# A change to a kernel

A Trainium2 kernel in raw Bass. Each change is traced through the code before it is run; then its result is given, and at the end why.

## The inputs

From the reference program:

~~~python
D_MODEL = 1024
BATCH = 1
SEQ = 256
DEPTH = 2
GRID_W = 64
MEM_LEN = 256
HEAD_DIM = 64
Q_BLOCK = 128
ROPE_THETA = 10000.0
LN_EPS = 1e-5
RMS_EPS = 1e-6
NA_HEADS = 4
NA_ROWS = 8
NA_COLS = 16
GQA_HEADS = 8
GQA_KV_HEADS = 2
GQA_GROUP = GQA_HEADS // GQA_KV_HEADS
MLA_HEADS = 4
MLA_Q_RANK = 256
MLA_KV_RANK = 128
MLA_NOPE = 64
MLA_ROPE = 32
MLA_V = 64
N_BRANCH = 3
A_WIDTH = NA_HEADS * HEAD_DIM
B_WIDTH = GQA_HEADS * HEAD_DIM
C_WIDTH = MLA_HEADS * MLA_V
IN_SPLITS = (A_WIDTH, A_WIDTH, A_WIDTH,
             B_WIDTH, GQA_KV_HEADS * HEAD_DIM, GQA_KV_HEADS * HEAD_DIM,
             MLA_Q_RANK, MLA_KV_RANK, MLA_ROPE,
             N_BRANCH * D_MODEL)
IN_COLS = sum(IN_SPLITS)
MEM_HEADS = 4
MEM_HEAD_DIM = D_MODEL // MEM_HEADS
D_FF = ((8 * D_MODEL // 3 + 127) // 128) * 128
N_EXPERTS = 8
TOP_K = 2
N_DENSE = (DEPTH + 1) // 2
N_MOE = DEPTH // 2
ALPHA = (2 * DEPTH) ** 0.25
BETA = (8 * DEPTH) ** -0.25
ATT_HEADS = D_MODEL // HEAD_DIM
MAX_REACH = 2048
def setup_inputs(seed=0):
    out = dict(first_inputs(seed))
    for name, value in second_inputs(seed + 1).items():
        if name != "x":
            out[name + "_2"] = value
    return out
def setup_inputs(seed=0):
    import zlib
    import numpy as np
    out = dict(_drawn_inputs(seed))
    spreads = {}
    factors = {'na_rpb': 2.83,
     'gqa_q_norm': 8.0,
     'gqa_k_norm': 8.0,
     'mla_q_norm': 4.377,
     'mla_kv_norm': 3.814,
     'ssm_a_re_2': 200.0,
     'ssm_glu_b_2': 8.0,
     'ssm_a_im_2': 30.76,
     'ssm_log_dt_2': 34.648,
     'ssm_b_re_2': 42.792,
     'ssm_b_im_2': 42.856,
     'ssm_c_re_2': 43.44,
     'ssm_c_im_2': 42.568}
    for name, (base, spread) in spreads.items():
        noise = np.random.default_rng([zlib.crc32(name.encode()), seed]).standard_normal(out[name].shape)
        drawn = base * np.exp(spread * noise) if base else spread * noise
        out[name] = jnp.asarray(drawn.astype(out[name].dtype))
    for name, factor in factors.items():
        out[name] = (out[name] * factor).astype(out[name].dtype)
    return out
~~~

## The kernel

This version passes the check below. Parts that the changes do not touch are left out, as marked.

~~~python
import itertools
from contextlib import ExitStack, contextmanager
import numpy as np
import concourse.bass as bass
from concourse import mybir
ALU = mybir.AluOpType
ACT = mybir.ActivationFunctionType
F32 = mybir.dt.float32
U32 = mybir.dt.uint32
AX = mybir.AxisListType
P = 128
T = 256
NT = T // P
D = 1024
KD = D // P
DEPTH = 2
GRID_W = 64
# ... lines 18 to 21 left out
NA_HEADS, NA_COLS = 4, 16
# ... lines 23 to 26 left out
D_FF = ((8 * D // 3 + 127) // 128) * 128
KF = D_FF // P
N_EXPERTS = 8
# ... lines 30 to 33 left out
Z_WIDTHS = [512, 512, 416, 512] + [512] * 6
# ... lines 35 to 43 left out
EVEN_IN, EVEN_OUT = 5120, 1536
# ... lines 45 to 52 left out
SLOT = 4096
NSLOT, ALL_SLOTS = 6, 5
HID_CHUNKS = D_FF // 256
DOWN_GROUPS = [3, 3, 3, 3, 2, 2, 2, 2, 2]
QUAD = 32
N_GROUPS, GROUP, PASSES = 2, 4, 3
LIGHT, FEW = 2 * QUAD, 3 * QUAD
SLOTS, PUT_BLOCKS = 2 * P + 2 * QUAD, 4
PASS_SLOT = (0, 2 * P, P)
PASS_HID = (0, 512, 256)
HID_ROW = 640
# ... lines 64 to 70 stand in the diff
SUM_CHUNKS = (1, 3, 5, 7)
SUM_STEP = 2
UNREAD_CHUNKS = [(0, 9)] + [(1, c) for c in range(2, HID_CHUNKS, 2)]
DOWN_TURNS = (((0, 1, 2),), ((0, 1), (2,)))
C_ID, C_COSB, C_SINB, C_COSC, C_SINC, C_COS2, C_SIN2, C_MASK = 0, 128, 192, 256, 288, 320, 336, 352
C_TIME, C_IOTA8 = 736, 992
# ... lines 77 to 80 left out
def few_slot(first, i):
    return (first + FEW_FIRST + i) % NSLOT
# ... lines 83 to 96 left out
        self.eng, self.sems = eng, sems
# ... lines 98 to 102 left out
    def at(self, name, count):
        return self.sems(name), self.value(name, count)
    def next(self, name, k=1):
        self.seen[name] = self.seen.get(name, 0) + k
        return self.at(name, self.seen[name])
# ... lines 108 to 111 left out
        before = dict(self.seen)
# ... lines 113 to 123 left out
    def __init__(self, name, n, views, filled="banks_filled", uses=0):
        self.name, self.n, self.views, self.filled = name, n, views, filled
        self.next, self.uses = 0, [uses] * n
        self.order = list(range(n))
    def emptied(self, b):
        return f"{self.name}{b}_emptied"
def program(nc, d, out, stop=None):
    ctx = ExitStack()
    with ctx:
        def sb(name, shape, dt=F32):
            return ctx.enter_context(nc.sbuf_tensor(name, shape, dt))
        sem_table = {}
        def sems(name):
# ... lines 137 to 151 stand in the diff
        stats = sb("stats", [P, NT, 2, 6])
        first_columns = sb("first_columns", [P, 2, KD])
# ... lines 154 to 156 left out
        smax = sb("smax", [P, 2, NT])
# ... lines 158 to 164 left out
        gate = sb("gate", [P, NT, N_EXPERTS + 1])
        tmp8 = sb("tmp8", [P, NT, N_EXPERTS])
        chosen = sb("chosen", [P, NT, N_EXPERTS])
        place = sb("place", [P, NT, N_EXPERTS + 1])
        most = sb("most", [P, 1])
        count_key = sb("count_key", [P, N_EXPERTS])
        ranked = sb("ranked", [P, N_EXPERTS])
        order_i = sb("order_i", [P, N_EXPERTS], U32)
        over_second = sb("over_second", [P, NT, N_EXPERTS])
        order_f = sb("order_f", [P, N_EXPERTS])
# ... lines 175 to 182 stand in the diff
        e_min = sb("e_min", [P, 2, 2, NT])
        e_sum = sb("e_sum", [P, 2, 2, NT])
        e_rec = sb("e_rec", [P, 2, 2, NT])
        pool_scale = sb("pool_scale", [P, POOL_W // P])
        headT = att[:, 0:4096]
        yT = att[:, 4096:6144].rearrange("p (k t) -> p k t", t=T)
# ... lines 189 to 230 left out
        few_hid = few_hid_flat.rearrange("p (b n) -> p b n", b=2)
        h_rows = att[:, 0:2048].rearrange("p (t n) -> p t n", t=NT)
        few_T = [[att[:, 2048 + k * SLOTS:2048 + (k + 1) * SLOTS] for k in range(KD)],
# ... lines 234 to 243 left out
        few_silu = head_gain[:, :].rearrange("p (b n) -> p b n", n=256)
# ... lines 245 to 299 left out
        pairs = Banks("pair", 2, pair_mem)
# ... lines 301 to 303 left out
        jobs, tiles_used = {}, [0]
        ended_in = {}
        block = ctx.enter_context(nc.Block())
# ... lines 307 to 312 stand in the diff
            return STAGES.index(stage) < n_stages
        PER_EXPERT = {"all_filled": HID_CHUNKS * 2 + 2, "all_pair0_emptied": 7, "all_pair1_emptied": 6,
                      "all_bank0_emptied": 3, "all_bank1_emptied": 3, "all_bank2_emptied": 3, "all_bank3_emptied": 2,
                      "silu_done": HID_CHUNKS}
        for s in range(ALL_SLOTS):
            PER_EXPERT[f"all{s}_landed"] = 16 * 4
# ... lines 319 to 322 left out
        IN_FEW_STEPS = {"picks_ready": NT * (N_GROUPS - 1), "gated_ready": N_GROUPS - 1, "few_silu_done": N_GROUPS * HID_CHUNKS * PASSES,
                        "last_half_ready": 1, "hidden_turned": N_GROUPS * HID_CHUNKS}
        @block.tensor
        def _(pe):
            L = Line(pe, sems)
# ... lines 328 to 333 stand in the diff
                ins = pe.matmul(o, lhsT, rhs, **flags)
                if slot_owed[0] is not None:
                    ins.then_inc(sems(slot_owed[0]), 1)
                    slot_owed[0] = None
                return ins
# ... lines 339 to 356 left out
            def end_late(ins, name):
                ring, b, _, use = jobs[name]
                filled["banks_filled"] += 1
                jobs[name] = (ring, b, filled["banks_filled"], use)
                end(ins)
            def end(ins, ring=banks):
                ins.then_inc(sems(ring.filled), 1)
            def emptied(name):
                ring, b, _, use = jobs[name]
                return L.at(ring.emptied(b), use)
# ... lines 367 to 390 left out
            def few_fill(loads=1):
                n = few_tiles[0]
                few_tiles[0] += 1
                s = few_slot(tiles_used[0], n)
                few_taken[s] += loads
                pe.wait_ge(*L.at(f"few{s}_landed", 16 * few_taken[s]))
                return s
            def few_pair(shared=False):
                if shared:
                    s = few_fill(2)
                    return [(s, 0), (s, SLOT // 2)]
                return [(few_fill(), 0), (few_fill(), 0)]
# ... lines 403 to 408 left out
            def product(name, lhsT, k_tiles, widths, group):
                tiles = weight_tiles(k_tiles, widths, group)
# ... lines 411 to 429 left out
            def entry(name, tname, src, widths, ready, in_halves=False):
                ahead, tiles, rows = {}, {}, set()
# ... lines 432 to 513 left out
            def heads(name, specs, filler=iter(()), steps=2, before=lambda i: None, behind=lambda i: None):
                n = len(specs)
                for i in range(n + 2):
                    filling[0] = (name, min(i, n - 1))
                    before(i)
                    if i < n:
                        qk, v, width, natural = specs[i]
# ... lines 521 to 537 left out
                    if i >= 2:
                        m = i - 2
                        qk, v, width, natural = specs[m]
# ... lines 541 to 829 left out
            def dense_ffn(name, tname):
                assert tiles_used[0] == first_ffn_tile
                outs, tiles = [], []
# ... lines 833 to 895 left out
            def first_accumulators(name):
                first = begin(pairs, (name, "A"), late=True)
# ... lines 898 to 908 left out
            def seven_rows(name, rows, sums, tokens_of, ready, each_row, last_sum=None):
                early, later = begin(pairs, (name, "A"), late=True), begin(pairs, (name, "B"), late=True)
# ... lines 911 to 1044 left out
            def few_up_pass(g, c, q, o, pair):
                for k in range(KD):
                    if c == 0 and q == 0:
                        pe.wait_ge(*emptied(("few_T", g, k)))
                    for j in range(4):
                        s, at = pair[owner(q, j)]
                        tile = weights[:, s, at + 512 * k:at + 512 * k + 512]
                        out, flow = o[QUAD * j:QUAD * j + QUAD, :], tile
                        if q == 1:
                            out = out[:, 0:256].rearrange("p (a n) -> p a n", a=2)
                            flow = tile.rearrange("p (a h n) -> p a h n", a=2, h=2)[:, :, j // 2, :]
                        ins = mm(out, few_T[g][k][:, quad_columns(q, j)], flow, start=(k == 0), stop=(k == KD - 1))
                        yield k == KD - 1, j, ins
# ... lines 1058 to 1073 left out
            def few_pass(q, steps, pair, name=None):
                (a, _), (b, _) = pair
                for last, j, ins in steps:
                    if last and a != b and (q, j) in ((1, 2), (2, 1)):
                        ins.then_inc(sems(f"few{a}_used"), 1)
                if name:
                    end_late(ins, name)
                if q and name:
# ... lines 1082 to 1095 stand in the diff
                        few_gather(1, c - 1)
                    if q == 1 and (g, c) == (0, PUT_CHUNK):
# ... lines 1098 to 1108 left out
            def few_down(g, passes):
# ... lines 1110 to 1114 left out
                for n, nk in enumerate(few_steps(g, passes)):
                    final = k0 + nk == KF
                    pe.wait_ge(*L.at("hidden_turned", HID_CHUNKS * g + (k0 + nk + 1) // 2))
                    for q in passes:
                        if q != 1:
                            pair = few_pair(shared=nk * D < SLOT)
# ... lines 1121 to 1179 left out
            def moe():
# ... lines 1181 to 1189 left out
                mm(o[:, 0:8], upper, chosen[:, 0, :], start=True, stop=True)
                mm(o[:, 8:16], ones, chosen[:, 0, :], start=True, stop=False)
# ... lines 1192 to 1201 stand in the diff
                after, L.seen = L.seen, seen
                with pe.Else():
                    for s in range(ALL_SLOTS):
                        pe.sem_inc(sems(f"all{s}_used"), 1)
                    for ring, used in zip((pairs, banks), uses):
                        for i in range(ring.n):
                            pe.wait_ge(*L.at(ring.emptied(i), used[i]))
# ... lines 1209 to 1212 left out
                    for s in range(NSLOT):
                        pe.sem_inc(sems(f"few{s}_used"), few_uses(tiles_used[0], s))
# ... lines 1215 to 1218 left out
            def ffn(l):
                if l == 0:
                    dense_ffn(("ffn", 0), ("hT", "ffn", l))
                else:
                    pe.wait_ge(*L.next("router_landed", 16))
                    o = begin(pairs, ("router", l), late=True)
                    for t in range(NT):
# ... lines 1226 to 1228 left out
                        for k in range(KD):
                            if k % 4 == 0:
                                pe.wait_ge(*emptied((("hT", "ffn", l), t, k // 4)))
# ... lines 1232 to 1235 left out
            def even():
# ... lines 1237 to 1387 left out
                tiles = []
# ... lines 1389 to 1408 left out
            def odd():
# ... lines 1410 to 1431 left out
                for c in range(2):
                    both, third = begin(pairs, ("do", c), late=True), begin(banks, ("do", c, "third"), late=True)
                    first, second, last = both[:, 0, :], both[:, 1, :], begin(banks, ("do", c, "last"), late=True)
# ... lines 1435 to 1490 left out
        def consumer(L):
            def filled(name):
                return L.at(jobs[name][0].filled, jobs[name][2])
            def bank(name):
                ring, b, _, _ = jobs[name]
                return ring.views[b], sems(ring.emptied(b))
            def emptied(name):
                ring, b, _, use = jobs[name]
                return L.at(ring.emptied(b), use)
            return filled, bank, emptied
# ... lines 1501 to 1503 left out
        def _(ve):
            L = Line(ve, sems)
            filled, bank, emptied = consumer(L)
            norms = [0]
            def link(ins):
                ins.then_inc(sems("vector_step"), 1)
                ve.wait_ge(*L.next("vector_step"))
# ... lines 1511 to 1532 left out
            def norm_slot():
                s = norms[0] % 2
                norms[0] += 1
                ve.wait_ge(*L.next(f"norm_par{s}_landed", 16))
                return norm_par[:, s, 0, :], norm_par[:, s, 1, :]
# ... lines 1538 to 1559 left out
                      .then_inc(sems("normed"), 1)
                else:
                    ve.scalar_tensor_tensor(h[:, t, :], h[:, t, :], rstd[:, t, 0:1], b, ALU.mult, ALU.add)\
                      .then_inc(sems("normed"), 1)
# ... lines 1564 to 1574 left out
                      .then_inc(sems("normed"), 1)
# ... lines 1576 to 1591 left out
                                        ALU.mult, ALU.mult).then_inc(sems("normed"), 1)
# ... lines 1593 to 1614 left out
            def mixer(l):
# ... lines 1616 to 1826 left out
                rows = hT[:, :, :].rearrange("p (r x) t -> p r x t", x=2)
# ... lines 1828 to 1852 left out
            def cross(l):
                memory = big_flat[:, 0:2048].rearrange("p (t n) -> p t n", t=NT)
                base = (first_ffn_tile + HID_CHUNKS + len(FEW_DOWN) if l else 0) + first_mem_tile
# ... lines 1856 to 1900 left out
                weight_sums(base + 6, xo_sums, 3)
                for m in range(1, MEM_HEADS):
                    store((name, "value", m), m)
# ... lines 1904 to 1909 stand in the diff
                ve.wait_ge(*emptied(("router", 1)))
                for t in range(NT):
                    ins = ve.max(top[:, t, :], logit[:, t, :])
                link(ins)
                for t in range(NT):
                    ins = ve.tensor_scalar(over_second[:, t, :], logit[:, t, :], top[:, t, 1:2], None, ALU.is_ge)
# ... lines 1916 to 1931 left out
                link(ve.memset(gate[:, :, 8:9], 0.0))
                ve.wait_ge(*filled(("counts",)))
                o, free = bank(("counts",))
# ... lines 1935 to 1941 stand in the diff
                ve.wait_ge(*filled(("places",)))
# ... lines 1943 to 1949 stand in the diff
                ranked_columns(place, rank_place)
                ve.wait_ge(*L.next("count_ready"))
# ... lines 1952 to 1969 left out
            def picks(g):
                for t in range(NT):
                    at = rank_place[:, t, :].rearrange("p (x g y) -> p g x y", x=2, g=2)[:, g, :, :]
                    first, third = pick[:, t, 0:2 * P], pick[:, t, 2 * P:SLOTS]
# ... lines 1974 to 1977 left out
                    ve.tensor_tensor(third.rearrange("p (y n) -> p y n", y=2),
                                     bc(const[:, C_TIME + 1 + LIGHT:C_TIME + 1 + FEW], 1, [P, 2, QUAD]),
                                     bc(at[:, 0, :], 2, [P, 2, QUAD]), ALU.is_equal).then_inc(sems("picks_ready"), 1)
                ve.wait_ge(*L.next("picks_ready", NT))
            def gated_picks(g):
                for t in range(NT):
# ... lines 1984 to 1988 left out
                    for copy_of in range(2):
                        own = 2 * P + (P + LIGHT) * copy_of
                        other = 2 * P + LIGHT + LIGHT * copy_of
                        o = gated[g][:, t, own:own + LIGHT].rearrange("p (y n) -> p y n", y=2)
                        ve.memset(gated[g][:, t, other:other + LIGHT], 0.0)
# ... lines 1994 to 2009 stand in the diff
                        ins = ve.transpose(dst, src)
                return ins
            def few_gathered(g, k):
                copy(("few_T", g, k), few_T[g][k], lambda o: o[:, 0:SLOTS])
# ... lines 2014 to 2016 left out
            def few_group(g):
                if g == 0:
                    few_put(0)
                    ve.wait_ge(*emptied(("few_put", 0)))
                    picks(1)
# ... lines 2022 to 2035 stand in the diff
                        if q == 1 and g == 0 and 1 <= c <= KD:
                            few_gathered(1, c - 1)
# ... lines 2038 to 2045 left out
                else:
# ... lines 2047 to 2052 left out
                    ve.tensor_copy(few_y[2][:, 512:D], o[:, 1, :]).then_inc(free, 1)
# ... lines 2054 to 2234 left out
            def rows_added_in_turn(name, par, alpha, halves=False):
                k5, k1 = d_kept
                early, early_free = bank((name, "A"))
# ... lines 2238 to 2268 left out
            def rows_added(name, par, alpha=1.0):
# ... lines 2270 to 2278 left out
                first, second = bank((name, "A"))[0], bank((name, "B"))[0]
# ... lines 2280 to 2306 left out
            def ffn(l):
                if l == 0:
                    ve.wait_ge(*filled((("hT", "ffn", l), 1, 1)))
# ... lines 2310 to 2317 stand in the diff
                            ve.wait_ge(*L.next("norm_par1_landed", 16))
                        pre_row(t, norm_par[:, 1, 0, :])
                    moe(row)
                    row(1)
                    norms[0] += 1
# ... lines 2323 to 2622 left out
        def _(act):
# ... lines 2624 to 2672 left out
            def rows(name, roots=1):
# ... lines 2674 to 2682 left out
            def crossed_chunk(name, c):
# ... lines 2684 to 2687 left out
                def gate(t, ready):
# ... lines 2689 to 2727 left out
            def mixer(l):
# ... lines 2729 to 2747 left out
                def keep(x, label):
                    gate = ("g", l, x)
# ... lines 2750 to 2851 left out
            for l in range(DEPTH):
# ... lines 2853 to 2871 left out
                if on(f"ffn{l}"):
# ... lines 2873 to 2877 left out
                    else:
# ... lines 2879 to 2881 left out
                        largest = act.value_load(most_i[0:1, 0:1], min_val=0, max_val=2 * KEY * T)
                        with act.If(largest > KEY * FEW):
                            with L.loop(N_EXPERTS, PER_EXPERT):
                                ffn_body(("ffn", l))
                        with act.Else():
                            for g in range(N_GROUPS):
                                for c in range(HID_CHUNKS):
# ... lines 2889 to 2896 stand in the diff
                act.wait_ge(*L.next("biases_set"))
                time = const[:, C_TIME:C_TIME + T]
                def turns(b):
# ... lines 2900 to 2904 left out
                    act.activation(S, C, ACT.Identity, bias=bias_values[:, 0:1]).then_inc(sems("turns_ready"), 1)
# ... lines 2906 to 2924 left out
                for t in range(NT):
                    row_root(t)
                    act.wait_ge(*L.at("normed", NT * 6 + 1 + 2 * t))
# ... lines 2928 to 2957 left out
                for f in range(4):
                    ins = act.activation(e_sig[:, f, :], o[:, f // 2, f % 2 * T:(f % 2 + 1) * T], ACT.Sigmoid,
                                         bias=ssm_cols[:, 1, f:f + 1])
# ... lines 2961 to 2984 left out
            if on("odd"):
                def opened(c):
                    g = odd_T[:, 4 * c:4 * c + 4, :]
                    act.activation(g, g, ACT.Silu).then_inc(sems("pool_gates_open"), 1)
                tiles = [("dz", 2), ("dz", 3)] + [("dgT", c) for c in range(4)]
                for i, name in enumerate(tiles):
                    if i:
                        act.wait_ge(*emptied(tiles[i - 1]))
# ... lines 2993 to 2995 left out
                act.wait_ge(*emptied(tiles[-1]))
# ... lines 2997 to 3010 left out
                act.activation(rstd[:, 1, 0:1], rstd[:, 1, 2:3], ACT.Sqrt, scale=1.0 / D, bias=rstd[:, 1, 1:2])\
                   .then_inc(sems("root_ready"), 1)
        @block.gpsimd
# ... lines 3014 to 3026 stand in the diff
                    gp.wait_ge(*L.at("rows_embedded", 1))
                    gp.wait_ge(*L.at("normed", NT * (n - 1) + (n == 8)))
                gp.dma_start(norm_par[:, n % 2, :, :].rearrange("p a n -> p (a n)"),
                             d["norms"][n:n + 1, :].to_broadcast([P, 2 * D])).then_inc(sems(f"norm_par{n % 2}_landed"), 16)
            gp.wait_ge(*L.next("const_landed", 16))
            gp.dma_start(router_w[:, :, :], d["router"].rearrange("p (k n) -> p k n", n=N_EXPERTS))\
              .then_inc(sems("router_landed"), 16)
            gp.dma_start(ssm_par[:, :, :], d["ssm_par"].rearrange("p (c j) -> p c j", c=3))\
              .then_inc(sems("ssm_par_landed"), 16)
            for l in range(DEPTH):
                if on(f"mix{l}"):
                    if l:
                        gp.wait_ge(*L.at("normed", NT * 2))
# ... lines 3040 to 3047 stand in the diff
                        for hh in range(2):
                            gp.dma_start(bias[:, hh, :, :], d["bias"][l, 2 * m + hh].rearrange("p (t k) -> p t k", t=NT))\
                              .then_inc(sems(f"bias{hh}_landed"), 16)
                if on(f"mem{l}"):
# ... lines 3052 to 3068 stand in the diff
                    gp.wait_ge(*L.next("pool_step"))
                def rotate(t):
                    for name in ("eq", "ek"):
                        for c in range(2):
                            gp.wait_ge(*emptied((name, c, t)))
# ... lines 3074 to 3083 left out
                    gp.tensor_tensor(x2, x2, t2, ALU.add).then_inc(sems("e_rotated"), 1)
                    gp.wait_ge(*L.next("e_rotated"))
                for b in range(SSM_TILES // 2):
                    S, C = sinT[:, b % 2, :, :], cosT[:, b % 2, :, :]
                    gp.wait_ge(*L.next("scans_ready"))
                    if b >= 2:
                        gp.wait_ge(*L.next("states_used"))
                    gp.tensor_tensor(ta, C, scanned[:, 1, :, :], ALU.mult)
                    gp.tensor_tensor(tb, S, scanned[:, 0, :, :], ALU.mult).then_inc(sems("pool_step"), 1)
                    gp.wait_ge(*L.next("pool_step"))
                    gp.tensor_tensor(ssm_state[b % 2][:, 1, :, :], ta, tb, ALU.add).then_inc(sems("im_ready"), 1)
                    gp.wait_ge(*L.next("im_ready"))
                    if b in (5, 6):
                        rotate(b - 5)
            if on("odd"):
# ... lines 3099 to 3108 stand in the diff
                i = n[0]
                n[0] += 1
                s = i % NSLOT
                if s in lent:
                    sp.wait_ge(*L.at(f"few{s}_used", lent.pop(s)))
                into(s, i // NSLOT, src, width)
            def load_all(i, src, width):
                s = i % ALL_SLOTS
                sp.wait_ge(*L.at(f"all{s}_used", i // ALL_SLOTS + 1))
                sp.dma_start(weights[:, s, 0:width], src).then_inc(sems(f"all{s}_landed"), 16)
            def into(s, before, src, width):
                if before:
                    sp.wait_ge(*L.at(f"slot{s}_used", before))
                sp.dma_start(weights[:, s, 0:width], src).then_inc(sems(f"slot{s}_landed"), 16)
# ... lines 3123 to 3132 left out
            def few_loads(first):
                taken = [0] * NSLOT
                fill = 0
                for g in range(N_GROUPS):
                    mine = [2 * g, 2 * g + 1, 4 + 2 * g, 5 + 2 * g]
                    parts = [("moe_up", 4096 * c, 4096, pair) for c in range(HID_CHUNKS) for pair in range(2)]
                    for passes in DOWN_TURNS[g]:
                        steps = few_steps(g, passes)
# ... lines 3141 to 3150 stand in the diff
                                if taken[s]:
                                    sp.wait_ge(*L.at(f"few{s}_used", taken[s]))
                                else:
                                    sp.wait_ge(*L.at(f"slot{s}_used", sum(j % NSLOT == s for j in range(first))))
                            sp.dma_start(weights[:, s, into:into + width], src).then_inc(sems(f"few{s}_landed"), 16)
                            if width == SLOT or into:
# ... lines 3157 to 3159 left out
            def token_row(t):
                sp.dma_start(h[:, t, :], d["x"][t * P:(t + 1) * P, :]).then_inc(sems(f"x{t}_landed"), 16)
            half = KD // 2 * Z_WIDTHS[0]
            token_row(0)
            sp.dma_start(const[:, C_ID:C_ID + P], d["const"][:, C_ID:C_ID + P]).then_inc(sems("ident_landed"), 16)
            sp.dma_start(weights[:, 0, 0:half], d["w_in"][0][:, 0:half]).then_inc(sems("half_tile_landed"), 16)
# ... lines 3166 to 3168 left out
            sp.dma_start(weights[:, 0, half:2 * half], d["w_in"][0][:, half:2 * half]).then_inc(sems("slot0_landed"), 16)
            n[0] += 1
            for l in range(DEPTH):
                if on(f"mix{l}"):
                    parts = weight_tiles(KD, Z_WIDTHS, KD)
                    for c, _, nk, w, off in parts[:4]:
                        if (l, c) != (0, 0):
                            load(d["w_in"][l][:, off:off + nk * w], nk * w)
                        if (l, c) == (0, 1):
                            sp.dma_start(const[:, P:C_END], d["const"][:, P:C_END]).then_inc(sems("const_landed"), 16)
# ... lines 3179 to 3192 left out
                if on(f"ffn{l}"):
                    if l == 0:
                        for src, width in expert(d["ffn_up"][0], d["ffn_down"][0], FEW_DOWN):
# ... lines 3196 to 3201 stand in the diff
                        sp.wait_ge(*L.next("count_ready"))
                        largest = sp.value_load(most_i[0:1, 0:1], min_val=0, max_val=2 * KEY * T)
# ... lines 3204 to 3209 stand in the diff
                                for i, (src, width) in enumerate(expert(up, down, DOWN_GROUPS)):
                                    load_all(i, src, width)
                        with sp.Else():
                            for _ in loads:
                                pass
                        lent.update((s, few_uses(first, s)) for s in range(NSLOT))
# ... lines 3216 to 3230 left out
            rows = out.rearrange("a (t p) n -> p (a t) n", p=P)
            parts = ((0, 0, D), (1, 0, D // 2), (1, D // 2, D))
            for t, a, z in parts:
                sp.wait_ge(*L.next("rows_done"))
                sp.dma_start(rows[:, t, a:z], h[:, t, a:z]).then_inc(sems("out_stored"), 16)
            sp.wait_ge(sems("out_stored"), 16 * len(parts))
# ... lines 3237 to 3239 left out
    out, at = np.empty((P, k // P * n), w.dtype), 0
    starts = [sum(widths[:c]) for c in range(len(widths))]
    for c, k0, nk, width, off in weight_tiles(k // P, widths, group):
# ... lines 3243 to 3249 left out
def _window_index():
    rows = T // GRID_W
    r, c = np.arange(T) // GRID_W, np.arange(T) % GRID_W
    first = np.clip(c - NA_COLS // 2, 0, GRID_W - NA_COLS)
# ... lines 3254 to 3269 left out
    for at, rot in ((C_COSB, HD), (C_COSC, ROPE_C)):
# ... lines 3271 to 3296 left out
def _layout(i):
# ... lines 3298 to 3301 left out
    norms = [(a["emb_ln_g"], a["emb_ln_b"])]
# ... lines 3303 to 3369 left out
~~~

## The check

Each version is built for the chip and then run in the instruction-level simulator with its race detector on. The run must end, and the outputs must be finite and agree with the reference within bounds. A version can fail by a data race, a semaphore race, a deadlock, NaN or inf, wrong values, a read of memory that it has not written, or a refusal by the build. The simulator fills memory that was never written with NaN and refuses most reads of bytes that still belong to an earlier tile.

## Change 1, to the kernel above

~~~diff
--- before.py
+++ after.py
@@ -64,7 +64,9 @@
 KEY = 8
 FEW_DOWN = [4, 4, 4, 4, 4, 2]
 LAST_DOWN = [4, 4, 4, 4, 2, 2, 2]
-FEW_FILLS = N_GROUPS * (GROUP * (HID_CHUNKS + len(FEW_DOWN) - 1) + 2)
+EARLY = 2
+EARLY_AT = 2048
+FEW_FILLS = N_GROUPS * (GROUP * (HID_CHUNKS + len(FEW_DOWN) - 1) + 2) - EARLY
 FEW_FIRST = -FEW_FILLS % NSLOT
 FEW_AHEAD = GROUP
 PUT_CHUNK = HID_CHUNKS - 1
@@ -137,15 +139,20 @@
             if name not in sem_table:
                 sem_table[name] = ctx.enter_context(nc.semaphore(name))
             return sem_table[name]
-        weights = sb("weights", [P, NSLOT, SLOT])
+        big_at = NSLOT * SLOT
+        after_big = big_at + NT * EVEN_IN
+        bias_at = after_big + 2048 + 1024 + 1024
+        tiles = sb("tiles", [P, bias_at + 2048 + SLOT])
+        weights = tiles[:, 0:big_at].rearrange("p (s n) -> p s n", n=SLOT)
+        big_flat = tiles[:, big_at:after_big]
+        hT = tiles[:, after_big:after_big + 2048].rearrange("p (k t) -> p k t", t=T)
+        prob, probT, bias = [tiles[:, at:at + 1024].rearrange("p (b t n) -> p b t n", b=2, t=NT)
+                             for at in (after_big + 2048, after_big + 3072, bias_at)]
+        gate_tokens = tiles[:, bias_at + 1024:bias_at + 2048]
+        norm_par = tiles[:, bias_at + 2048:bias_at + 2048 + SLOT].rearrange("p (s a n) -> p s a n", s=2, a=2)
+        early_at = [bias_at, big_at + EARLY_AT]
         h = sb("h", [P, NT, D])
-        hT = sb("hT", [P, KD, T])
-        big_flat = sb("big", [P, NT * EVEN_IN])
         att = sb("att", [P, 6144])
-        prob = sb("prob", [P, 2, NT, T])
-        probT = sb("probT", [P, 2, NT, T])
-        bias = sb("bias", [P, 2, NT, T])
-        norm_par = sb("norm_par", [P, 2, 2, D])
         head_gain = sb("head_gain", [P, 1024])
         const = sb("const", [P, C_END])
         k_rope = sb("k_rope", [P, NT, ROPE_C])
@@ -175,8 +182,9 @@
         rank_place = sb("rank_place", [P, NT, N_EXPERTS])
         rank_gate = sb("rank_gate", [P, NT, N_EXPERTS])
         bias_values = sb("bias_values", [P, 3])
-        gate_tokens = sb("gate_tokens", [P, 1024])
-        most_i = sb("most_i", [P, 1], mybir.dt.int32)
+        moe_i = sb("moe_i", [P, 4], mybir.dt.int32)
+        most_i, where_i, other_i = moe_i[:, 0:1], moe_i[:, 1:3], moe_i[:, 3:4]
+        class_key, first_bonus = gate[:, 0, 0:N_EXPERTS], gate[:, 1, 0:N_EXPERTS]
         ssm_par = sb("ssm_par", [P, 3, SSM_TILES])
         ssm_s = sb("ssm_s", [P, 16, SSM_TILES])
         ssm_cols = sb("ssm_cols", [P, 2, 4])
@@ -307,6 +315,7 @@
         first_mem_tile = len(Z_WIDTHS) + 2 + 3 + 2
         first_ffn_tile = first_mem_tile + 4 + 4
         first_odd_tile = first_ffn_tile + HID_CHUNKS + len(FEW_DOWN) + len(Z_WIDTHS) + 2 + 3 + 2 + 4 + 4 + 8 + 1 + 2 + 2 + 2
+        first_moe_tile = first_ffn_tile + HID_CHUNKS + len(FEW_DOWN) + len(Z_WIDTHS) + 2 + 3 + 2 + 8
         STAGES = ["emb", "mix0", "mem0", "ffn0", "mix1", "mem1", "ffn1", "even", "odd"]
         n_stages = len(STAGES) if stop is None else STAGES.index(stop) + 1
         def on(stage):
@@ -328,6 +337,7 @@
             filled = {"banks_filled": 0, "all_filled": 0}
             few_tiles, few_taken = [0], [0] * NSLOT
             all_tiles = [0]
+            first_at = []
             slot_owed = [None]
             filling = [None]
             def mm(o, lhsT, rhs, **flags):
@@ -1082,14 +1092,41 @@
                     slot_owed[0] = f"few{b}_used"
                 elif q:
                     ins.then_inc(sems(f"few{b}_used"), 1)
+            def first_expert_rows(c, k, where):
+                base = few_slot(tiles_used[0], 3 * c + 1) * SLOT + 512 * k
+                return tiles[:, base:base + early_at[0] - few_slot(tiles_used[0], 1) * SLOT + 512][:, bass.ds(where, 512)]
+            def few_early_pass(c, q, o, s, other):
+                w = QUAD if q == 1 else 2 * QUAD
+                for k in range(KD):
+                    if c == 0 and q == 0:
+                        pe.wait_ge(*emptied(("few_T", 0, k)))
+                    for x in range(2):
+                        tile = weights[:, s, 512 * k:512 * k + 512] if x else first_expert_rows(c, k, first_at[q // 2])
+                        at = PASS_SLOT[q] + w * x
+                        ins = mm(o[w * x:w * x + w, :], few_T[0][k][:, at:at + w], tile, start=(k == 0), stop=(k == KD - 1))
+                        if (q, k, x) == (2, KD - 1, 0):
+                            ins.then_inc(sems(f"few{other}_used"), 1)
+                end_late(ins, ("few_up", 0, c, q))
+                if q:
+                    slot_owed[0] = f"few{s}_used"
             def few_up(g, c):
-                pair = few_pair()
+                early = g == 0 and c < EARLY
+                if early:
+                    pe.wait_ge(*L.at(f"early{c}_landed", 16))
+                    mine, other = few_fill(), few_fill()
+                else:
+                    pair = few_pair()
                 for q in range(PASSES):
-                    if q == 2:
+                    if q == 2 and early:
+                        mine = few_fill()
+                    elif q == 2:
                         pair = few_pair()
                     name = ("few_up", g, c, q)
                     o = begin(banks, name, late=True)
-                    few_pass(q, few_up_pass(g, c, q, o, pair), pair, name)
+                    if early:
+                        few_early_pass(c, q, o, mine, other)
+                    else:
+                        few_pass(q, few_up_pass(g, c, q, o, pair), pair, name)
                     if q == 0 and (g, c) == (0, 0):
                         few_put(0)
                     if q == 1 and g == 0 and 1 <= c <= KD:
@@ -1192,10 +1229,15 @@
                 end(mm(o[:, 8:16], upper, chosen[:, 1, :], start=False, stop=True))
                 unread_products(6)
                 largest = few_gather_all(0)
+                assert early_at[0] - early_at[1] == SLOT * (few_slot(tiles_used[0], 1) - few_slot(tiles_used[0], 4))
                 start = counts()
                 seen, uses = dict(L.seen), [list(ring.uses) for ring in (pairs, banks)]
                 pairs.next = banks.next = 0
                 with pe.If(largest <= KEY * FEW):
+                    pe.wait_ge(*L.next("where_ready"))
+                    for i in range(2):
+                        first_at.append(pe.value_load(where_i[0:1, i:i + 1], min_val=0, max_val=early_at[0]
+                                                      - few_slot(tiles_used[0], 1) * SLOT))
                     few_group(0)
                     few_group(1)
                     few_last_sums_ended()
@@ -1904,6 +1946,9 @@
                 rows_added_in_turn(("xo", l), norm_slot(), ALPHA, True)
             def route():
                 ve.memset(ones, 1.0)
+                link(ve.tensor_scalar(first_bonus, const[:, C_IOTA8:C_IOTA8 + 8], 0.0, 0.5, ALU.is_equal, ALU.mult))
+                ve.scalar_tensor_tensor(first_bonus, const[:, C_IOTA8:C_IOTA8 + 8], -1.0 / 16, first_bonus,
+                                        ALU.mult, ALU.add)
                 ve.wait_ge(*filled(("router", 1)))
                 o, free = bank(("router", 1))
                 ve.tensor_copy(logit[:, :, :], o[:, 0, 0:NT * 8].rearrange("p (t n) -> p t n", t=NT)).then_inc(free, 1)
@@ -1935,7 +1980,12 @@
                 ve.scalar_tensor_tensor(count_key[:, :], o[:, 0:8], float(KEY), iota8, ALU.mult, ALU.subtract).then_inc(free, 1)
                 ve.wait_ge(*emptied(("counts",)))
                 link(ve.max(ranked[:, :], count_key[:, :]))
-                ve.max_index(order_i[:, :], ranked[:, :], count_key[:, :]).then_inc(sems("order_ready"), 1)
+                link(ve.scalar_tensor_tensor(class_key, count_key[:, :], ranked[:, 3:4], first_bonus,
+                                             ALU.is_ge, ALU.add))
+                link(ve.max(order_f[:, :], class_key))
+                ve.max_index(order_i[:, :], order_f[:, :], class_key).then_inc(sems("order_ready"), 1)
+                ve.wait_ge(*L.next("order_ready"))
+                ve.tensor_tensor(other_i[:, :], order_i[:, 0:1], order_i[:, 4:5], ALU.add).then_inc(sems("other_ready"), 1)
                 link(ve.tensor_scalar(most[:, :], ranked[:, 4:5], float(KEY * (FEW - LIGHT)), ranked[:, 0:1], ALU.add, ALU.max))
                 ve.tensor_copy(most_i[:, :], most[:, :]).then_inc(sems("count_ready"), 1)
                 ve.wait_ge(*L.next("chosen_ready"))
@@ -1943,7 +1993,6 @@
                 o, free = bank(("places",))
                 ve.tensor_tensor(place[:, :, 0:8], o[:, 0:16].rearrange("p (t n) -> p t n", t=NT), chosen[:, :, :],
                                  ALU.mult).then_inc(free, 1)
-                ve.wait_ge(*L.next("order_ready"))
                 link(ve.tensor_copy(order_f[:, :], order_i[:, :]))
                 link(ve.tensor_tensor(by_rank[:, :, :], bc(order_f[:, :], 2, [P, 8, 8]), bc(iota8, 1, [P, 8, 8]), ALU.is_equal))
                 ve.wait_ge(*emptied(("places",)))
@@ -1994,16 +2043,17 @@
                         ins = ve.tensor_tensor(o, third, bc(at[:, 0, :], 2, [P, 2, QUAD]), ALU.mult)
                 ins.then_inc(sems("gated_ready"), 1)
                 L.passed("gated_ready")
-            def few_turned(c, q):
-                for j in range(4):
+            def few_turned(c, q, early=False):
+                for j in range(2 if early else 4):
                     rows = slice(QUAD * j, QUAD * j + QUAD)
                     for r in range(4):
-                        if q == 1:
+                        if q == 1 and not early:
                             cols = slice(PASS_HID[q] + QUAD * r, PASS_HID[q] + QUAD * r + QUAD)
                             at = (2 * c + j // 2) * SLOTS + PASS_SLOT[q] + QUAD * (j % 2)
                             src, dst = few_hid[rows, c % 2, cols], few_hidT[QUAD * r:QUAD * r + QUAD, at:at + QUAD]
                         else:
-                            src = few_hid[rows, c % 2, PASS_HID[q]:PASS_HID[q] + 2 * P]\
+                            at = PASS_HID[2 if early else q]
+                            src = few_hid[rows, c % 2, at:at + 2 * P]\
                                 .rearrange("p (a r n) -> p a r n", a=2, r=4)[:, :, r, :]
                             dst = few_hidT[QUAD * r:QUAD * r + QUAD, 2 * c * SLOTS:2 * (c + 1) * SLOTS]\
                                 .rearrange("p (a n) -> p a n", a=2)[:, :, PASS_SLOT[q] + QUAD * j:PASS_SLOT[q] + QUAD * j + QUAD]
@@ -2022,14 +2072,17 @@
                     gated_picks(1)
                 for c in range(HID_CHUNKS):
                     for q in range(PASSES):
-                        w = P if q == 1 else 2 * P
+                        early = q == 1 and g == 0 and c < EARLY
+                        w, rows, at = (2 * P, 2 * QUAD, PASS_HID[2]) if early else (P if q == 1 else 2 * P, P, PASS_HID[q])
                         ve.wait_ge(*L.next("few_silu_done"))
                         ve.wait_ge(*filled(("few_up", g, c, q)))
                         o, free = bank(("few_up", g, c, q))
-                        ve.tensor_tensor(few_hid[:, c % 2, PASS_HID[q]:PASS_HID[q] + w],
-                                         few_silu[:, (PASSES * c + q) % 4, 0:w], o[:, w:2 * w], ALU.mult).then_inc(free, 1)
+                        ve.tensor_tensor(few_hid[0:rows, c % 2, at:at + w], few_silu[0:rows, (PASSES * c + q) % 4, 0:w],
+                                         o[0:rows, w:2 * w], ALU.mult).then_inc(free, 1)
                         ve.wait_ge(*emptied(("few_up", g, c, q)))
-                        ins = few_turned(c, q)
+                        ins = few_turned(c, q, early)
+                        if early:
+                            link(ins)
                         if q == PASSES - 1:
                             ins.then_inc(sems("hidden_turned"), 1)
                             L.passed("hidden_turned")
@@ -2310,8 +2363,11 @@
                     link(ve.tensor_scalar(h[:, :, :], h[:, :, :], ALPHA, None, ALU.mult))
                     dense_ffn(("ffn", 0))
                 else:
-                    after = norm_slot()
+                    after = [norm_par[:, norms[0] % 2, i, :] for i in range(2)]
+                    norms[0] += 1
                     def row(t, between=lambda: None):
+                        if t == 0:
+                            ve.wait_ge(*L.next("norm_par0_landed", 16))
                         row_norm(t, *after)
                         between()
                         if t == 0:
@@ -2889,8 +2945,9 @@
                                     for q in range(PASSES):
                                         act.wait_ge(*filled(("few_up", g, c, q)))
                                         o, _ = bank(("few_up", g, c, q))
-                                        w = P if q == 1 else 2 * P
-                                        act.activation(few_silu[:, (PASSES * c + q) % 4, 0:w], o[:, 0:w], ACT.Silu)\
+                                        early = q == 1 and g == 0 and c < EARLY
+                                        w, used = (2 * P, 2 * QUAD) if early else (P if q == 1 else 2 * P, P)
+                                        act.activation(few_silu[0:used, (PASSES * c + q) % 4, 0:w], o[0:used, 0:w], ACT.Silu)\
                                            .then_inc(sems("few_silu_done"), 1)
             if on("even"):
                 tau = ssm_s[:, 4, :]
@@ -3014,13 +3071,20 @@
         def _(gp):
             L = Line(gp, sems)
             filled, bank, emptied = consumer(L)
-            norms = [0]
             gp.memset(bias_values[:, 0:1], ROUND)
             gp.memset(bias_values[:, 2:3], RMS_EPS)
             gp.memset(bias_values[:, 1:2], TURN / 4).then_inc(sems("biases_set"), 1)
-            def norm_params():
-                n = norms[0]
-                norms[0] += 1
+            def first_expert_at():
+                span = float(early_at[0] - few_slot(first_moe_tile, 1) * SLOT)
+                gp.wait_ge(*L.next("order_ready"))
+                gp.tensor_copy(smax[:, 0, 0:1], order_i[:, 0:1]).then_inc(sems("pool_step"), 1)
+                gp.wait_ge(*L.next("pool_step"))
+                gp.tensor_scalar(smax[:, 1, 0:1], smax[:, 0, 0:1], 0.0, span, ALU.is_equal, ALU.mult)
+                gp.tensor_scalar(smax[:, 1, 1:2], smax[:, 0, 0:1], 0.0, span, ALU.is_gt, ALU.mult)\
+                  .then_inc(sems("pool_step"), 1)
+                gp.wait_ge(*L.next("pool_step"))
+                gp.tensor_copy(where_i[:, :], smax[:, 1, :]).then_inc(sems("where_ready"), 1)
+            def norm_params(n):
                 if n >= 10:
                     gp.wait_ge(*L.at("row_summed", NT))
                 elif n >= 2:
@@ -3040,8 +3104,8 @@
                     gp.dma_start(head_gain[:, :], d["head_gain"][l:l + 1, :].to_broadcast([P, 1024]))\
                       .then_inc(sems("head_gain_landed"), 16)
                     if l == 0:
-                        norm_params()
-                        norm_params()
+                        norm_params(0)
+                        norm_params(1)
                     for m in range(PAIRS_A):
                         if m or l:
                             gp.wait_ge(*emptied((("m", l - (m == 0)), "score", (m - 1) % PAIRS_A)))
@@ -3052,17 +3116,22 @@
                     gp.wait_ge(*L.at("merged", 4 * (l + 1)))
                     gp.dma_start(big_flat[:, 0:2048].rearrange("p (t n) -> p t n", t=NT),
                                  d["mem"].rearrange("(t p) n -> p t n", p=P)).then_inc(sems("mem_landed"), 16)
-                    norm_params()
-                    norm_params()
+                    norm_params(5 if l else 2)
+                    if l == 0:
+                        norm_params(3)
                 if on(f"ffn{l}"):
-                    norm_params()
+                    norm_params(7 if l else 4)
+                    if l:
+                        first_expert_at()
+                        gp.wait_ge(*filled(("few_up", 0, 0, PASSES - 1)))
+                        norm_params(6)
             if on("even"):
                 gp.wait_ge(*L.at("normed", NT * 6 + 1))
                 gp.dma_start(att[:, 2048:4096], d["ssm_w"]).then_inc(sems("ssm_w_landed"), 16)
                 gp.dma_start(ssm_cols[:, :, :], d["ssm_vec"].rearrange("p (c k) -> p c k", c=2))\
                   .then_inc(sems("ssm_vec_landed"), 16)
-                norm_params()
-                norm_params()
+                norm_params(8)
+                norm_params(9)
                 ta, tb = pool_tmp
                 def stepped(ins):
                     ins.then_inc(sems("pool_step"), 1)
@@ -3099,10 +3168,11 @@
                 gp.wait_ge(*L.at("row_summed", NT))
                 gp.dma_start(att[:, 4096:6144], d["window"]).then_inc(sems("window_landed"), 16)
                 gp.dma_start(pool_scale[:, :], d["pool_scale"]).then_inc(sems("pool_scale_landed"), 16)
-                norm_params()
+                norm_params(10)
         @block.sync
         def _(sp):
             L = Line(sp, sems)
+            filled, bank, emptied = consumer(L)
             n = [0]
             lent = {}
             def load(src, width):
@@ -3141,10 +3211,14 @@
                         parts += [("moe_down", D * sum(steps[:n]), D * nk, pair) for n, nk in enumerate(steps)
                                   for pair in range(2) if 2 * pair in passes]
                     for name, at, width, pair in parts:
-                        for x in (2 * pair, 2 * pair + 1):
-                            if name == "moe_up" and at == 0:
+                        early = g == 0 and name == "moe_up" and at < EARLY * SLOT
+                        for x in ((1, 0), (3,))[pair] if early else (2 * pair, 2 * pair + 1):
+                            if name == "moe_up" and at == (EARLY * SLOT if g == 0 and x in (0, 2) else 0):
                                 mine[x] = sp.value_load(order_i[0:1, mine[x]:mine[x] + 1], min_val=0, max_val=N_EXPERTS - 1)
-                            src = d[name][bass.ds(mine[x], 1)].rearrange("e p n -> p (e n)")[:, at:at + width]
+                            if early and (at, x) == (0, 0):
+                                sp.wait_ge(*L.next("other_ready"))
+                                other = sp.value_load(other_i[0:1, 0:1], min_val=0, max_val=N_EXPERTS - 1)
+                            src = d[name][bass.ds(other if early and x == 0 else mine[x], 1)].rearrange("e p n -> p (e n)")[:, at:at + width]
                             s = few_slot(first, fill)
                             into = SLOT // 2 if width < SLOT and x % 2 else 0
                             if into == 0:
@@ -3196,6 +3270,13 @@
                             load(src, width)
                     else:
                         first = n[0]
+                        assert first == first_moe_tile
+                        sp.wait_ge(*L.at("normed", NT * 5))
+                        sp.dma_start(tiles[:, early_at[0]:early_at[0] + SLOT], d["moe_up"][0][:, 0:SLOT])\
+                          .then_inc(sems("early0_landed"), 16)
+                        sp.wait_ge(*filled((("xo", l), 5)))
+                        sp.dma_start(tiles[:, early_at[1]:early_at[1] + SLOT], d["moe_up"][0][:, SLOT:2 * SLOT])\
+                          .then_inc(sems("early1_landed"), 16)
                         sp.wait_ge(*L.next("order_ready"))
                         loads = few_loads(first)
                         ahead = [next(loads) for _ in range(FEW_AHEAD)]
@@ -3204,6 +3285,8 @@
                         with sp.If(largest > KEY * FEW):
                             for s in ahead:
                                 sp.wait_ge(*L.at(f"few{s}_landed", 16))
+                            for i in range(EARLY):
+                                sp.wait_ge(*L.at(f"early{i}_landed", 16))
                             with L.loop(N_EXPERTS, PER_EXPERT) as ex:
                                 up = d["moe_up"][bass.ds(ex, 1)].rearrange("e p n -> p (e n)")
                                 down = d["moe_down"][bass.ds(ex, 1)].rearrange("e p n -> p (e n)")
~~~

### Trace

1. Hunks in order.
- Constants: `EARLY`, `EARLY_AT` and `FEW_FILLS - EARLY`, which also moves `FEW_FIRST`.
- Allocation: one `tiles` buffer replaces weights, big, hT, prob, probT, bias, gate_tokens and norm_par. `moe_i` has 4 columns. `class_key` and `first_bonus` alias `gate`.
- `first_moe_tile` and `first_at` are added.
- PE: `first_expert_rows`, `few_early_pass`, a new `few_up`, an assert, a wait on `where_ready` and two register loads.
- VE: `first_bonus`, `class_key`, a new order, `other_i`, a moved wait on `order_ready`, the early form of `few_turned`, a changed norm wait.
- ACT: partial rows for early q=1.
- GpSimd: explicit norm numbers, `first_expert_at`, delayed norm 6.
- SP: early fill order, `other`, two early DMAs, waits in the `If`.

2. Sizes. Old columns: 24576+2048+10240+1024+1024+1024+4096+1024 = 45056. New: `bias_at` = 24576+10240+4096 = 38912, and +2048+4096 = 45056. Growth is three int32 columns, 12 bytes. `norm_par` starts at 40960, so its slot 0 is 40960 to 43008. Early 0 covers 38912 to 43008: bias, gate_tokens and exactly norm slot 0. Early 1 is 26624 to 30720, which is big columns 2048 to 6144.

3. Slot numbers. `D_FF` = 2816, `HID_CHUNKS` = 11. `FEW_FILLS` = 132-2 = 130 and `FEW_FIRST` = 2. `first_ffn_tile` = 17+8 = 25; `first_moe_tile` = 25+17+10+2+3+2+8 = 67. The value base in `cross` gives 42+17 = 59, plus 8 = 67, so the SP assert agrees. `few_slot(67,i)` = (3+i)%6: slots 3,4,5,0,1,2. The PE assert: 38912-26624 = 12288, and 4096*(4-1) = 12288. The last fill, 129, takes slot 0, and normal tile 67 takes slot 1, so the ring continues correctly.

4. Dynamic read. For c=0, base = 16384+512k; `where` is 0 or 38912-16384 = 22528, giving slot 4 or 38912+512k. For c=1, base = 4096+512k, giving slot 1 or 26624+512k. The slice is 23040 wide, so 22528+512 ends exactly at its end. Contents: `moe_up[0]` columns 0:4096 and 4096:8192 match chunks 0 and 1.

5. Does expert 0 always sit at rank 0 or 4? `class_key` is 1-i/16 for the four largest counts and -i/16 for the rest, with +0.5 for expert 0. Heavy minimum is 1-7/16 = 0.5625; light expert 0 has 0.5, above all other light ones (at most -0.0625). Heavy expert 0 has 1.5. Expert 0 therefore has rank 0 or 4, all values are distinct, and the four heavy ones stay first. `other_i` = order[0]+order[4]; one term is 0, so the sum is the other expert. Limits use `ranked`, still sorted by count, so the class split is sound.

6. Does the VE chain hold? `ve.max(ranked)`, `class_key` and `ve.max(order_f)` are each linked. `max_index` increments `order_ready`, VE waits, then reads `order_i` for `other_i`. The later `tensor_copy(order_f, order_i)` overwrites `order_f` after that wait, so the removed wait is replaced by an earlier one. `first_bonus` is linked between its two writes, and later links precede its reader.

7. Does something overwrite `gate[:, 1, 0:8]` between its write and `class_key`, or does `class_key` destroy real gates? The visible write there is `ve.memset(gate[:, :, 8:9], 0.0)`, column 8 only. The lines computing gates are left out (1916 to 1931 or 1952 to 1969). VE waits for `chosen_ready` only after `count_ready`, which fits gates being made afterwards, but it does not prove it. This stays a residual risk.

8. `first_expert_at`. GpSimd waits for `order_ready`, copies order[0] to `smax[:, 0, 0:1]`, waits on `pool_step`, and writes (==0)*22528 and (>0)*22528. It waits again, then casts to `where_i` and raises `where_ready`. If order[0]=0, rank 0 reads early and rank 4 reads `other`; otherwise the reverse. All operands are SBUF, as the Trainium skill's GPSIMD page requires, and each core reads its own partitions. The second `pool_step` covers two consecutive instructions; each core handles them in turn, and both lie before the increment.

9. SP fills. c=0: x=1 into slot 3, x=0 (`other`) into slot 4, x=3 into slot 5. c=1: slots 0, 1, 2 in the same order. At c=2, `at` = 8192 = `EARLY*SLOT`, so `mine[0]` and `mine[2]` are then loaded from `order_i` before use. For group 1 all four load at `at` = 0. Fill total for group 0's up part is 6+36 = 42 against 44, matching `- EARLY`. `other_ready` is waited for in the four fills ahead of the `If`.

10. PE releases. c=0: q=0 releases nothing; q=1 sets `slot_owed` for slot 3, paid by the first matmul of q=2. At (2,7,0) slot 4 is released on its last possible reader. After q=2 slot 5 is owed and paid by the next matmul. c=1 does slots 0, 1, 2 likewise. Fill 6 waits `few3_used` ≥ 1 and fill 7 waits `few4_used` ≥ 1; both arrive in c=0. Fill 8 waits slot 5, paid no later than c=1 q=0. Fill 11 waits slot 2, paid at c=2 q=0. No cycle. The Trainium skill's TensorE page has matmuls complete in program order, so an increment on a later one covers its predecessors.

11. Matmul shapes. q=0 and q=2: 64 columns at `PASS_SLOT[q]+64x` into rows 64x. q=1: 32 columns at 256+32x into rows 32x. Output is 512 fp32, one bank. Each `start` at k=0 clears only the quadrants written, per the Trainium skill's PSUM page, and x=0 and x=1 occupy different quadrants. `first_at[q//2]` is rank 0 for q=0,1 and rank 4 for q=2. x=1 uses rank 1 and rank 5, matching `mine`.

12. Early q=1 on ACT and VE. ACT writes `few_silu[0:64, .., 0:256]`; VE multiplies with `o[0:64, 256:512]` into `few_hid[0:64, c%2, 256:512]`. Rows 64 to 127 were not written and are not read. Transposes for j=0,1 go to token columns 256+32j of both hidden blocks, where the old form puts expert `j%2`. q=2 then overwrites the same `few_hid` columns: is the earlier transpose finished? `if early: link(ins)` closes it.

13. Early 0 overwrite. Norm 4 uses slot 0, and `normed` ≥ 10 means norms 0 to 4 are done; mixer 1, the reader of bias, precedes norm 4. Norm 6 is loaded only after `filled(("few_up", 0, 0, 2))`, the last reader of early 0, and VE waits `norm_par0_landed` at row 0. Norm 5 and norm 7 use slot 1. Norm 7 is issued before GpSimd blocks, so no cycle appears. Other readers of `gate_tokens` are in left-out lines.

14. Early 1 overwrite. SP waits `filled((("xo", l), 5))`, with `consumer(L)` now defined in that block. `memory` occupies big columns 0:2048 only; the users of 2048:6144, and MoE views there, are left out. PE waits `early1_landed` before c=1.

15. Fallback branch. SP waits both early semaphores before its loop. GpSimd's wait on a few-path count relies on the tail of PE's `Else`, left out. The name `tiles` is rebound only as locals of other functions in the printed lines.

16. Weighing. No printed line yields a fault. The riskiest access is the register-addressed moving operand into the early regions, closed by `early{c}_landed`, `where_ready` and the delayed norm 6. Remaining doubt lies in the aliases of `gate` and of big columns 2048:6144. The forecast is a pass.

Verdict before the run: it passes the check (chance of passing: 77 in 100).

### Result

The version passed the check.

## Why change 1 passed

A near version read memory that it had not written, or went out of bounds:

~~~text
RuntimeError: Attempt to read data for sbuf tensor tiles_49 (id: 14) accessed memory that's potentially conflicting with
  - weights (line 136, 
~~~

From that version to this one:

~~~diff
--- before.py
+++ after.py
@@ -140,16 +140,15 @@
                 sem_table[name] = ctx.enter_context(nc.semaphore(name))
             return sem_table[name]
-        tiles_at = -(-nc.sbuf_base // 32) * 32
-        weights = sb("weights", [P, NSLOT, SLOT])
-        big_flat = sb("big", [P, NT * EVEN_IN])
-        hT = sb("hT", [P, KD, T])
-        prob = sb("prob", [P, 2, NT, T])
-        probT = sb("probT", [P, 2, NT, T])
-        bias = sb("bias", [P, 2, NT, T])
-        gate_tokens = sb("gate_tokens", [P, 1024])
-        norm_par = sb("norm_par", [P, 2, 2, D])
         big_at = NSLOT * SLOT
-        bias_at = big_at + NT * EVEN_IN + 2048 + 1024 + 1024
-        tiles = nc.alloc_sbuf_tensor_at("tiles", [P, bias_at + SLOT], F32, offset=tiles_at)
+        after_big = big_at + NT * EVEN_IN
+        bias_at = after_big + 2048 + 1024 + 1024
+        tiles = sb("tiles", [P, bias_at + 2048 + SLOT])
+        weights = tiles[:, 0:big_at].rearrange("p (s n) -> p s n", n=SLOT)
+        big_flat = tiles[:, big_at:after_big]
+        hT = tiles[:, after_big:after_big + 2048].rearrange("p (k t) -> p k t", t=T)
+        prob, probT, bias = [tiles[:, at:at + 1024].rearrange("p (b t n) -> p b t n", b=2, t=NT)
+                             for at in (after_big + 2048, after_big + 3072, bias_at)]
+        gate_tokens = tiles[:, bias_at + 1024:bias_at + 2048]
+        norm_par = tiles[:, bias_at + 2048:bias_at + 2048 + SLOT].rearrange("p (s a n) -> p s a n", s=2, a=2)
         early_at = [bias_at, big_at + EARLY_AT]
         h = sb("h", [P, NT, D])
@@ -2083,4 +2082,6 @@
                         ve.wait_ge(*emptied(("few_up", g, c, q)))
                         ins = few_turned(c, q, early)
+                        if early:
+                            link(ins)
                         if q == PASSES - 1:
                             ins.then_inc(sems("hidden_turned"), 1)
~~~

The easiest place to break was the moving operand of `first_expert_rows`. One register, `where`, takes it either to a weight slot (16384 + 512k for chunk 0, 4096 + 512k for chunk 1) or to an early copy (38912 + 512k, 26624 + 512k). Both targets must therefore lie inside one tensor. Here they do: `tiles = sb("tiles", [P, bias_at + 2048 + SLOT])` owns all 45056 columns, and `weights`, `big_flat`, `bias`, `gate_tokens` and `norm_par` are views of it.

The near version allocated `weights`, `big`, `bias` and the rest separately, then laid a second tensor over them with `alloc_sbuf_tensor_at`. Its message refuses a read through `tiles_49` of bytes that conflict with `weights`. The reading instruction is not named; likely it is this matmul operand. The repair also adds `if early: link(ins)`, which orders the early q=1 transposes before q=2 rewrites the same `few_hid` columns (step 12); the message does not report that hazard. The deciding rule, that bytes are read under the tensor that they still belong to, comes from the message and the check's text, not from a skill page.

The contents are kept right by `early{c}_landed`, by `where_ready`, and by `norm_params(6)` coming only after `filled(("few_up", 0, 0, PASSES - 1))`, since early copy 0 covers norm slot 0 (40960 to 43008). What either version does on a chip is not run.

The trace in hindsight. The forecast was right. Steps 2 and 4 decided it: they place every range inside the single `tiles` tensor and end the dynamic slice exactly at 22528 + 512 = 23040. Step 13 closes the overlap with norm slot 0. The trace never states the ownership rule that the near version broke, so it reached the safe layout by bounds alone. Steps 7, 13, 14 and 15 leaned on left-out lines (writers of `gate`, readers of `gate_tokens`, users of big columns 2048:6144, the tail of PE's `Else`). The pass settles the doubts on `gate` and the big columns for the tested inputs in the simulator; the `Else` branch is settled only if a run took it, which is not shown.

To carry over. When a register offset lets one operand reach several buffers, check that all of them are views of one allocated tensor, because this simulator refuses most reads through an overlaid tensor of bytes that still belong to another tensor. Then check who last read and next writes each reused range.
